# A change to a kernel

A Trainium2 kernel in raw Bass. Each change is traced through the code before it is run; then its result is given, and at the end why.

## The inputs

From the reference program:

~~~python
D_MODEL = 2048
BATCH = 1
SEQ = 256
DEPTH = 1
GRID_W = 64
CTX_LEN = 256
N_MIXERS = 2
S5_GROUP = 16
S5_GROUPS = D_MODEL // S5_GROUP
S5_STATE = 64
S5_DT_MIN = 0.001
S5_DT_MAX = 0.1
HG_HEADS = 16
HG_DK = D_MODEL // HG_HEADS
HG_DV = D_MODEL // HG_HEADS
HG_CHUNK = 32
MLP_HIDDEN = 4 * D_MODEL
NORM_EPS = 1e-6
DEPTH_2 = 2
CONV_DIM = D_MODEL // 2
CONV_GROUPS = 8
CONV_GROUP_DIM = CONV_DIM // CONV_GROUPS
CONV_WIDTH = 31
CONV_PAD = (CONV_WIDTH - 1) // 2
SGU_DIM = D_MODEL // 2
SGU_HEADS = 8
SGU_HEAD_DIM = SGU_DIM // SGU_HEADS
CHUNK = 128
IN_DIM = 2 * CONV_DIM + 2 * SGU_DIM
MIX_DIM = CONV_DIM + SGU_DIM
FNET_GROUPS = 8
FNET_GROUP_DIM = D_MODEL // FNET_GROUPS
D_FF = ((8 * D_MODEL + 3 * 256 - 1) // (3 * 256)) * 256
N_EVEN = (DEPTH_2 + 1) // 2
N_ODD = DEPTH_2 // 2
RMS_EPS = 1e-6
LN_EPS = 1e-5
_first_inputs = second_inputs
_narrow_inputs = second_inputs
_drawn_inputs = setup_inputs
def setup_inputs(seed=0):
    out = dict(first_inputs(seed))
    for name, value in second_inputs(seed + 1).items():
        if name != "x":
            out[name + "_2"] = value
    return out
def setup_inputs(seed=0):
    import zlib
    import numpy as np
    out = dict(_drawn_inputs(seed))
    spreads = {}
    factors = {}
    for name, (base, spread) in spreads.items():
        noise = np.random.default_rng([zlib.crc32(name.encode()), seed]).standard_normal(out[name].shape)
        drawn = base * np.exp(spread * noise) if base else spread * noise
        out[name] = __import__('jax').numpy.asarray(drawn.astype(out[name].dtype))
    for name, factor in factors.items():
        out[name] = (out[name] * factor).astype(out[name].dtype)
    return out
~~~

## The kernel

This version passes the check below. Parts that the changes do not touch are left out, as marked.

~~~python
from contextlib import ExitStack
import numpy as np
import concourse.bass as bass
from concourse import mybir
F32 = mybir.dt.float32
F32R = mybir.dt.float32r
I32 = mybir.dt.int32
ALU = mybir.AluOpType
ACT = mybir.ActivationFunctionType
AX = mybir.AxisListType
P = 128
D = 2048
KT = D // P
TOK = 256
# ... lines 15 to 21 left out
UK, UN = 4, 512
SLOTS = 4
NT = UN // P
HALF = TOK // 2 + 1
EPS = 1e-6
LN_EPS = 1e-5
ds = bass.ds
def dft_tables():
    n = np.arange(TOK)
    ang = 2.0 * np.pi * ((n[:, None] * n[None, :]) % TOK) / TOK
    cos, sin = np.cos(ang) / np.sqrt(TOK), np.sin(ang) / np.sqrt(TOK)
    channels = [t[dt * P:(dt + 1) * P, 0:HALF] for t in (cos, sin) for dt in range(2)]
    odd = -sin[0:P]
    odd[0] = cos[P]
    sign = -np.ones((P, 1))
# ... lines 37 to 45 stand in the diff
    sel_c = np.zeros((P, 2, P // 2), np.float32)
    for g in range(P):
        sel_g[g, g % 2, g // 2] = 1.0
    for r in range(P):
        g, h = divmod(r, GRP)
        sel_c[r, g % 2, (g // 2) * GRP + h] = 1.0
    eye = np.tile(np.eye(GRP, dtype=np.float32), (GT, 1))
    eye_c = np.tile(np.eye(NCH, dtype=np.float32), (P // NCH, 1))
    group = np.repeat(np.eye(GT, dtype=np.float32), GRP, axis=0)
    spread = np.tile(np.eye(GRP, dtype=np.float32), (GT, L))
    return np.concatenate([sel_g.reshape(P, P), sel_c.reshape(P, P), eye, eye_c, group, spread], axis=1)
# ... lines 57 to 64 left out
def two_layer_kernel(nc, a, out):
    ctx = ExitStack()
    with ctx:
        def sem(name):
            return ctx.enter_context(nc.semaphore(name))
        size_of = {F32: 4, F32R: 4, I32: 4}
        class Region:
            def __init__(self, start, end):
                self.at, self.end = start, end
            def __call__(self, name, shape, dt=F32):
                n = size_of[dt] * int(np.prod(shape[1:]))
                t = nc.alloc_sbuf_tensor_at(name, shape, dt, offset=self.at)
                self.at += (n + 31) // 32 * 32
                assert self.at <= self.end, (name, self.at - self.end)
                return t
        KB = 1024
        whole = Region((nc.sbuf_base + 63) // 64 * 64, nc.sbuf_usable_end)
# ... lines 82 to 89 stand in the diff
        work_at = whole.at
        cols, at = {}, 0
        for name, n in [("b_mod", 64), ("mix_post", 16), ("mlp_pre", 16), ("mlp_post", 16), ("s5_d", 16),
                        ("mix_g", 32), ("ffn_g", 32), ("final_g", 16), ("fnet_b", 16), ("dw_b", 8),
                        ("cln_g", 8), ("cln_b", 8), ("sln_g", 8), ("sln_b", 8), ("dw_w", 248)]:
# ... lines 95 to 97 left out
        s5 = Region(work_at, whole.end)
# ... lines 99 to 132 left out
        adarow = s5("adarow", [P, UN])
# ... lines 134 to 160 left out
        w_hi = gm("w_hi", [P, SLOTS, UK * UN], F32R)
        w_lo = gm("w_lo", [P, SLOTS, UK * UN], F32R)
# ... lines 163 to 167 left out
        tmp = gm("tmp", [P, 2, NT, TOK])
        rs = gm("rs", [P, 2, TOK])
# ... lines 170 to 177 left out
        QZ = 8 * KB
        wsr = Region(hid_at + QZ, hid_at + QZ + 4 * KB)("wsr", [P, 8, P])
        wst = Region(hid_at + QZ + 4 * KB, hid_at + 2 * QZ)("wst", [P, 8, P])
        vt = Region(hid_at + 3 * QZ, y_at)("vt", [P, 2, 8, P])
        W_CONV, PAD = 31, 15
        CONV_POOL = 2
        pad_w = TOK + 2 * PAD
        conv_in = Region(y_at, y_at + 16 * KB)("conv_in", [P, 8, pad_w])
        conv_sq = Region(y_at, y_at + QZ)("conv_sq", [P, 8, TOK])
        sgub = Region(y_at + 15 * KB, y_at + 16 * KB)("sgub", [8, P])
# ... lines 188 to 192 left out
        acc = ctx.enter_context(nc.psum_tensor("acc", [P, 8, 512], F32))
        ps = [acc[:, i, :] for i in range(8)]
# ... lines 195 to 248 left out
        REST = FF % (KT * P) // UN
# ... lines 250 to 253 left out
        w_ab_in, w_ab_out, w_fnet = wv(a["ab_w_in_2"][0]), wv(a["ab_w_out_2"][0]), wv(a["fnet_w_out_2"][0])
# ... lines 255 to 258 left out
        AB_IN = (MLP[0] + 32 * MLP_PARTS, MLP[1] + 8 * MLP_PARTS)
        AB_OUT = (AB_IN[0] + 32, AB_IN[1] + 8)
        FFN0 = (AB_OUT[0] + 16, AB_OUT[1] + 4)
        FFN_UNITS, FFN_BLOCKS = 48 * FULL + 8 * REST + 4 * REST, 12 * FULL + 2 * REST + 4
        FNET = (FFN0[0] + FFN_UNITS, FFN0[1] + FFN_BLOCKS)
        FFN1 = (FNET[0] + 16, FNET[1] + 4)
        UNITS, BLOCKS = FFN1[0] + FFN_UNITS, FFN1[1] + FFN_BLOCKS
        HID0, HID1 = 4 * MLP_PARTS, 4 * MLP_PARTS + 4 * FULL + REST
        CH = 4
# ... lines 268 to 284 stand in the diff
            def __init__(self, n, block, post, gain, shift, sq, to_xin):
                self.n, self.block, self.post, self.gain, self.shift = n, block, post, gain, shift
                self.sq, self.to_xin = sq, to_xin
                self.xn = NCK * [0, 1, 3, 5].index(n)
                self.x0 = X_SEAM.get(n)
# ... lines 290 to 300 left out
        def GEMM_SP(sp):
            def unit(u, slot, src, k, col, early=None):
                if early is not None and early < SLOTS:
                    sp.wait_ge(ada_unit, ADA_UNITS - SLOTS + early + 1)
                else:
                    sp.wait_ge(lo_ready, u - (SLOTS - 1))
                sp.dma_start(raw[:, slot, :, :], src[:, ds(k * UK, UK), ds(col, UN)]).then_inc(raw_ready[slot], 16)
            def block_(u, src, col, k0=0):
                for k in range(4):
                    unit(u + k, k, src, k0 + k, col)
            for k in range(4):
                unit(k, k, w_glu, k, 0, early=k)
            block_(4, w_glu, D)
# ... lines 314 to 317 left out
            def glu(i):
                block_(8 * i, w_glu, i * UN)
                block_(8 * i + 4, w_glu, i * UN + D)
            with sp.Fori(1, 4) as i:
                glu(i)
            with sp.Fori(0, MLP_PARTS) as q:
                with sp.Fori(0, 4) as i:
                    block_(32 * q + (4 * i + MLP[0]), w_in, q * (4 * UN) + i * UN)
                with sp.Fori(0, 4) as i:
                    block_(32 * q + (4 * i + (MLP[0] + 16)), w_out, i * UN, q * 4)
            with sp.Fori(0, 2) as i:
                block_(8 * i + AB_IN[0], w_ab_in, i * UN)
                block_(8 * i + (AB_IN[0] + 4), w_ab_in, i * UN + D // 2)
            with sp.Fori(0, 4) as i:
                block_(4 * i + (AB_IN[0] + 16), w_ab_in, i * UN + D)
            sp.wait_ge(conv_in_ready, 1)
# ... lines 334 to 341 stand in the diff
                        block_(48 * q + (8 * i + base), w_gate[l], q * (4 * UN) + i * UN)
                        block_(48 * q + (8 * i + (base + 4)), w_up[l], q * (4 * UN) + i * UN)
                    with sp.Fori(0, 4) as i:
                        block_(48 * q + (4 * i + (base + 32)), w_down[l], i * UN, q * 4)
                b2 = base + 48 * FULL
                with sp.Fori(0, REST) as i:
                    block_(8 * i + b2, w_gate[l], i * UN + FULL * 4 * UN)
                    block_(8 * i + (b2 + 4), w_up[l], i * UN + FULL * 4 * UN)
                b3 = b2 + 8 * REST
                for v in range(4 * REST):
                    unit(b3 + v, v % SLOTS, w_down[l], 4 * FULL + v % REST, v // REST * UN)
            ffn(0, FFN0[0])
            block_(FNET[0], w_fnet, 0)
            sp.wait_ge(x_rs, 3)
            sp.dma_start(dft[:, :], a["c_dft"]).then_inc(dft_in, 16)
            with sp.Fori(1, 4) as i:
                block_(4 * i + FNET[0], w_fnet, i * UN)
            ffn(1, FFN1[0])
            for t in range(4):
                dh, th = divmod(t, 2)
                sp.wait_ge(final_sb, t + 1)
                sp.dma_start(out[0, th * P:(th + 1) * P, dh * (D // 2):(dh + 1) * (D // 2)],
# ... lines 364 to 370 stand in the diff
                    pe.wait_ge(folded, blk - 1)
                for k in range(units):
                    slot = (slot0 + k) % SLOTS
                    if ready is not None:
                        ready(k)
                    pe.wait_ge(lo_ready, u + (k + 1))
# ... lines 377 to 388 stand in the diff
            def hid_from(part):
                return lambda k: pe.wait_ge(hid_ready, part + (k + 2))
            def seam(s):
                pe.wait_ge(folded, s.block - 1)
                if s.post:
                    for c in range(NCK):
                        pe.wait_ge(y_sq, NCK * s.n + c + 1)
                        for k in range(CH * c, CH * (c + 1)):
                            ins = pe.matmul(ps[0][:, 0:TOK], ones, s.sq[:, k, :], start=(k == 0), stop=(k == KT - 1))
                    ins.then_inc(y_sum, 1)
                for c in range(NCK):
                    pe.wait_ge(x_sq, NCK * s.n + c + 1)
                    for k in range(CH * c, CH * (c + 1)):
                        ins = pe.matmul(ps[1][:, 0:TOK], ones, s.sq[:, k, :], start=(k == 0), stop=(k == KT - 1))
                ins.then_inc(x_sum, 1)
            def mixer():
                pe.wait_ge(folded, AB_OUT[1])
                pe.wait_ge(sgu_in, 32)
# ... lines 407 to 444 stand in the diff
                def channels(g):
                    pe.wait_ge(f_even, g // 2 + 1)
                    if g >= 2:
                        pe.wait_ge(f1_sb, g - 1)
                    o = ps[2 * (g % 2)]
                    for dt in range(2):
                        pe.matmul(o[:, 0:HALF], hf[:, 2 * g + dt, 0:P], dft_c[:, dt, :], start=(dt == 0), stop=(dt == 1))
                    for dt in range(2):
                        pe.matmul(o[:, TOK:TOK + HALF], odd[:, 2 * g + dt, :], dft_c[:, 2 + dt, :],
                                  start=(dt == 0), stop=False, skip_group_check=True)
                    for dt in range(2):
                        ins = pe.matmul(o[0:1, TOK:TOK + HALF], hf[:, 2 * g + dt, P:P + 1], dft_c[:, dt, :],
                                        start=False, stop=(dt == 1), skip_group_check=True)
                    ins.then_inc(f1_done, 1)
                def tokens(g):
# ... lines 460 to 462 left out
                    for k in range(2):
                        o = ps[4 + g % 2][:, k * TOK:(k + 1) * TOK]
                        for t in range(2):
                            ins = pe.matmul(o, tmp[:, g % 2, t, k * P:(k + 1) * P], dft_t[:, t, :], start=(t == 0), stop=(t == 1))
# ... lines 467 to 472 left out
            def ffn(base, n, hid0):
                u0, b0 = base
                def sum_of_squares():
                    pe.wait_ge(x_red, n)
                    for part in range(2):
                        ins = pe.matmul(ps[4][:, 0:TOK], ones, conv_tmp[:, part, :], start=(part == 0), stop=(part == 1))
                    ins.then_inc(x_sum, 1)
                def gate_up(u, blk):
                    block_(u, blk, 0, hid)
                    block_(u + 4, blk + 1, 1, hid)
                def down(q):
                    with pe.Fori(0, 2) as i:
                        for j in range(2):
                            block_(48 * q + (8 * i + (u0 + 32 + 4 * j)), 12 * q + (2 * i + (b0 + 8 + j)), j, xin,
                                   hid_from(4 * q + hid0))
                block_(u0, b0, 0, hid, xin_from(X_SEAM[n]), between=sum_of_squares)
                pe.wait_ge(x_ms, n + 1)
                block_(u0 + 4, b0 + 1, 1, hid)
                with pe.Fori(1, 4) as i:
                    gate_up(8 * i + u0, 2 * i + b0)
                down(0)
                with pe.Fori(1, FULL) as q:
                    with pe.Fori(0, 4) as i:
# ... lines 496 to 498 left out
                with pe.Fori(0, REST) as i:
                    gate_up(8 * i + u1, 2 * i + b1)
                u2, b2 = u1 + 8 * REST, b1 + 2 * REST
                for c in range(4):
                    block_(u2 + REST * c, b2 + c, c % 2, xin, hid_from(hid0 + 4 * FULL), REST, REST * c % SLOTS)
            def transpose_x_rows(b):
# ... lines 505 to 507 left out
                for k in range(8):
                    for t in range(2):
                        o = ps[4 * (1 - b) + k // 2]
                        ins = pe.transpose(o[:, k % 2 * TOK + t * P:k % 2 * TOK + (t + 1) * P],
                                           x_rows[:, t, (8 * b + k) * P:(8 * b + k + 1) * P], ident)
# ... lines 513 to 516 left out
            for b in range(8):
                if b in (3, 4):
                    pe.wait_ge(x_turned, b - 2)
                block_(4 * b, b, b % 2, xin, z_from if b == 0 else None,
                       between=(lambda b=b: transpose_x_rows(b - 2)) if b in (2, 3) else None)
            seam(SEAMS[0])
            with pe.Fori(0, MLP_PARTS) as q:
                with pe.Fori(0, 2) as i:
                    for j in range(2):
                        block_(32 * q + (8 * i + (MLP[0] + 4 * j)), 8 * q + (2 * i + (MLP[1] + j)), j, xin, xin_from(X_SEAM[0]))
                with pe.Fori(0, 2) as i:
                    for j in range(2):
                        block_(32 * q + (8 * i + (MLP[0] + 16 + 4 * j)), 8 * q + (2 * i + (MLP[1] + 4 + j)), j, hid, hid_from(4 * q))
            seam(SEAMS[1])
            with pe.Fori(0, 4) as i:
# ... lines 532 to 540 stand in the diff
            with pe.Fori(0, 2) as i:
                for j in range(2):
                    block_(8 * i + (FNET[0] + 4 * j), 2 * i + (FNET[1] + j), j, xin,
                           lambda k: pe.wait_ge(f_lo, 2 * (k + 1)))
            ffn(FFN1, 4, HID1)
            seam(SEAMS[5])
            for t in range(4):
                dh, th = divmod(t, 2)
                for k in range(8):
                    pe.wait_ge(xn_ready, SEAMS[5].xn + 2 * dh + k // 4 + 1)
                    ins = pe.transpose(ps[2 * t + k // 4][:, k % 4 * P:(k % 4 + 1) * P], hf[:, 8 * dh + k, th * P:(th + 1) * P], ident)
                ins.then_inc(final_tr, 1)
        def first_high_parts(act, slots):
            for slot in slots:
                act.wait_ge(raw_ready[slot], 16 * (ADA_UNITS // SLOTS + 1))
                act.activation(w_hi[:, slot, :], raw[:, slot, :, :].rearrange("p k n -> p (k n)"), ACT.Copy).then_inc(hi_ready, 1)
        def first_low_parts(dve, slots):
            for slot in slots:
                dve.wait_ge(hi_ready, slot + 1)
                dve.tensor_tensor(w_lo[:, slot, :], raw[:, slot, :, :].rearrange("p k n -> p (k n)"),
                                  w_hi[:, slot, :].bitcast(F32), ALU.subtract).then_inc(lo_ready, 1)
        def GEMM_ACT(act):
            def split_unit(u, slot, dma, early=False):
                act.wait_ge(raw_ready[slot], dma)
                if not early:
                    act.wait_ge(pe_unit, u - (SLOTS - 1))
                act.activation(w_hi[:, slot, :], raw[:, slot, :, :].rearrange("p k n -> p (k n)"), ACT.Copy).then_inc(hi_ready, 1)
            ADA_DMA = ADA_UNITS // SLOTS
            def split(grp, early=False, slots=range(SLOTS)):
                for slot in slots:
                    split_unit(4 * grp + slot, slot, 16 * grp + 16 * (ADA_DMA + 1), early)
            def seam(s):
                if s.post:
                    for c in range(NCK):
                        act.wait_ge(*((y_added, c + 2) if s.n == 0 else (folded, s.block - NCK + c + 1)))
                        act.activation(s.sq[:, CH * c:CH * (c + 1), :], y[:, CH * c:CH * (c + 1), :], ACT.Square).then_inc(y_sq, 1)
                    act.wait_ge(y_ms, s.n + 1)
                    act.activation(rs[:, 0, :], rs[:, 0, :], ACT.Sqrt).then_inc(y_root, 1)
# ... lines 579 to 581 left out
                act.activation(rs[:, 1, :], rs[:, 1, :], ACT.Sqrt).then_inc(x_root, 1)
                if s.to_xin:
                    for c in range(NCK):
                        act.wait_ge(xn_ready, s.xn + c + 1)
                        if s.shift:
                            for k in range(CH * c, CH * (c + 1)):
# ... lines 588 to 590 left out
                        act.activation(xin[:, CH * c:CH * (c + 1), 0:TOK], hf[:, CH * c:CH * (c + 1), :], ACT.Copy).then_inc(xin_hi, 1)
            def join_raw(n, grp, blk):
                gain, k0 = RAW_GAIN[n], X_SEAM[n]
                for c in range(NCK):
                    split(grp + 1 + c)
                    act.wait_ge(folded, blk + c + 1)
                    for k in range(CH * c, CH * (c + 1)):
                        ins = act.activation(hid[:, k, 0:TOK], xr[:, k, :], ACT.Identity, scale=gain(k))
                    ins.then_inc(xin_hi, 1)
                    act.activation(y[:, CH * c:CH * (c + 1), :], xr[:, CH * c:CH * (c + 1), :], ACT.Square).then_inc(x_sq, 1)
                act.wait_ge(x_ms, n + 1)
                act.activation(rs[:, 1, :], rs[:, 1, :], ACT.Sqrt).then_inc(x_root, 1)
            def hidden(blk, chunk, half, dst):
                act.wait_ge(folded, blk + 1)
                act.activation(dst[:, ds(CH * chunk, CH) if not isinstance(chunk, int) else slice(CH * chunk, CH * (chunk + 1)), 0:TOK],
                               tmp[:, half], ACT.Copy).then_inc(hid_hi, 1)
            def square_x(s, c):
                act.wait_ge(*((x_new, NCK * s.n + c + 1) if s.post else (folded, s.block - NCK + c + 1)))
                act.activation(s.sq[:, CH * c:CH * (c + 1), :], xr[:, CH * c:CH * (c + 1), :], ACT.Square).then_inc(x_sq, 1)
            def ffn(base, s):
                g0, b0 = base[0] // 4, base[1]
                def gate_up(grp, blk, chunk):
                    split(grp + 1)
                    act.wait_ge(folded, blk + 1)
                    act.activation(tmp[:, 0], tmp[:, 0], ACT.Silu).then_inc(gate_act, 1)
# ... lines 616 to 634 left out
            def copy_x(b):
                act.wait_ge(x_rows_tr, b + 1)
                act.activation(xr[:, 8 * b:8 * b + 8, :].rearrange("p k t -> p (k t)"),
                               acc[:, 4 * (1 - b):4 * (1 - b) + 4, :].rearrange("p b n -> p (b n)"), ACT.Copy).then_inc(x_turned, 1)
            act.wait_ge(z_lo, KT)
            act.wait_ge(ada_done, 1)
            for i in range(4):
                for g in (2 * i + 1, 2 * i + 2):
# ... lines 643 to 646 left out
                    if g == 2 * i + 2:
# ... lines 648 to 650 left out
                        act.activation(tmp[:, 1], sums[1], ACT.Sigmoid).then_inc(folded, 1)
# ... lines 652 to 654 left out
            with act.Fori(0, MLP_PARTS) as q:
                with act.Fori(0, 2) as i:
                    for j in range(2):
# ... lines 658 to 660 left out
                        act.activation(tmp[:, j], sums[j], ACT.Relu).then_inc(relu_done, 1)
                        hidden(8 * q + (2 * i + (MLP[1] + j)), 2 * i + j, j, hid)
                with act.Fori(0, 4) as i:
# ... lines 664 to 666 left out
            for j in range(8):
                split(G + 1 + j)
                if j in (0, 2):
                    continue
                place, func = {1: (8, ACT.Sigmoid), 3: (12, ACT.Sigmoid)}.get(j, (4 * j, ACT.Gelu))
                act.wait_ge(pe_unit, AB_IN[0] + 4 * j + 4)
                act.wait_ge(folded, AB_IN[1] + j)
# ... lines 674 to 701 stand in the diff
            for g in range(9):
                if g < 8:
                    act.wait_ge(f1_done, g + 1)
                    if g >= 2:
                        act.wait_ge(f2_done, g - 1)
                    src, dst = ps[2 * (g % 2)], tmp[:, g % 2, 0:2, :]
                    act.activation(dst[:, :, 0:HALF], src.rearrange("p (a t) -> p a t", a=2)[:, :, 0:HALF], ACT.Copy)
                    act.activation(dst[:, 0, HALF:TOK], src[:, P - 1:0:-1], ACT.Copy)
                    act.activation(dst[:, 1, HALF:TOK], src[:, TOK + P - 1:TOK:-1], ACT.Identity, scale=dft_sign).then_inc(f1_sb, 1)
                if g:
                    act.wait_ge(f2_done, g)
                    act.activation(xin[:, 2 * g - 2:2 * g, 0:TOK], ps[4 + (g - 1) % 2].rearrange("p (k t) -> p k t", k=2), ACT.Copy).then_inc(f_hi, 1)
# ... lines 714 to 716 left out
            for t in range(4):
                act.wait_ge(final_tr, t + 1)
                act.activation(out_rows[:, t, :], acc[:, 2 * t:2 * t + 2, :].rearrange("p b n -> p (b n)"), ACT.Copy).then_inc(final_sb, 1)
        def GEMM_DVE(dve):
            MUL, ADD, SUB = ALU.mult, ALU.add, ALU.subtract
            def split(grp, slots=range(SLOTS)):
                for slot in slots:
                    dve.wait_ge(hi_ready, 4 * grp + (slot + 1))
                    dve.tensor_tensor(w_lo[:, slot, :], raw[:, slot, :, :].rearrange("p k n -> p (k n)"),
                                      w_hi[:, slot, :].bitcast(F32), SUB).then_inc(lo_ready, 1)
            def fold(units_done, half, dst):
                dve.wait_ge(pe_unit, units_done)
                dve.tensor_copy(dst, sums[half]).then_inc(folded, 1)
            def fold_into(units_done, blk, half, dst):
                dve.wait_ge(pe_unit, units_done)
                dve.wait_ge(folded, blk)
                dve.tensor_tensor(dst, dst, sums[half], ADD).then_inc(folded, 1)
            def chunk(c):
                return slice(CH * c, CH * (c + 1)) if isinstance(c, int) else ds(CH * c, CH)
            def rest(dst, src, k, done):
                return dve.tensor_tensor(dst[:, k, TOK:2 * TOK], src, dst[:, k, 0:TOK].bitcast(F32), SUB).then_inc(done, 1)
            def rsqrt(n, src, part, ms, root, done, width, eps):
                dve.tensor_scalar(rs[:, part, :], src, 1.0 / width, eps, MUL, ADD).then_inc(ms, 1)
                dve.wait_ge(root, n)
                dve.reciprocal(rs[:, part, :], rs[:, part, :]).then_inc(done, 1)
                dve.wait_ge(done, n)
            def seam(s):
                n = s.n
                if s.post:
                    dve.wait_ge(y_sum, n + 1)
                    rsqrt(n + 1, ps[0][:, 0:TOK], 0, y_ms, y_root, y_rs, D, EPS)
                    for c in range(NCK):
                        for k in range(CH * c, CH * (c + 1)):
                            ins = dve.scalar_tensor_tensor(y[:, k, :], y[:, k, :], s.post(k), rs[:, 0, :], MUL, MUL)
                        ins.then_inc(y_normed, 1)
                        dve.wait_ge(y_normed, NCK * n + c + 1)
                        dve.tensor_tensor(xr[:, chunk(c), :], xr[:, chunk(c), :], y[:, chunk(c), :], ADD).then_inc(x_new, 1)
                dve.wait_ge(x_sum, n + 1)
                rsqrt(n + 1, ps[1][:, 0:TOK], 1, x_ms, x_root, x_rs, D, EPS)
                for c in range(NCK + 1):
# ... lines 757 to 760 left out
                    if c and s.to_xin:
                        dve.wait_ge(xin_hi, s.x0 + c)
                        rest(xin, hf[:, chunk(c - 1), :], chunk(c - 1), xin_ready)
            def fourier(s):
# ... lines 765 to 767 left out
                def even_odd(c):
# ... lines 769 to 773 left out
                    dve.tensor_tensor(odd[:, chunk(c), 1:P], low, high, SUB).then_inc(f_odd, 1)
# ... lines 775 to 787 left out
            def join_raw(n, units, blk, bias):
                gain, grp = RAW_GAIN[n], units // 4
                for c in range(NCK):
                    split(grp + 1 + c, range(SLOTS if c < NCK - 1 else SLOTS - 1))
                    if bias:
                        dve.wait_ge(pe_unit, units + 4 * c + 4)
                        dve.wait_ge(folded, blk + c)
# ... lines 795 to 801 left out
                    dve.wait_ge(xin_hi, X_SEAM[n] + c + 1)
                    for k in range(CH * c, CH * (c + 1)):
                        ins = dve.scalar_tensor_tensor(hid[:, k, TOK:2 * TOK], xr[:, k, :], gain(k), hid[:, k, 0:TOK].bitcast(F32), MUL, SUB)
                    ins.then_inc(xin_ready, 1)
# ... lines 806 to 811 left out
            def ffn(base, s, hid0, gate0):
# ... lines 813 to 815 left out
                def gate_up(grp, blk, n, gate, c):
# ... lines 817 to 819 left out
                    dve.wait_ge(folded, blk)
                    dve.tensor_tensor(tmp[:, 0], sums[0], rstd, MUL).then_inc(folded, 1)
                    split(grp + 2, (0,))
                    dve.wait_ge(gate_act, gate + 1)
                    dve.tensor_tensor(tmp[:, 0], tmp[:, 0], rstd, MUL).then_inc(scaled, 1)
# ... lines 825 to 827 left out
                    dve.tensor_tensor(tmp[:, 1], sums[1], tmp[:, 0], MUL).then_inc(folded, 1)
# ... lines 829 to 856 left out
            with dve.Fori(0, 4) as i:
# ... lines 858 to 862 left out
                dve.tensor_tensor(y[:, chunk(i), :], tmp[:, 0], tmp[:, 1], MUL).then_inc(y_added, 1)
# ... lines 864 to 867 left out
            with dve.Fori(0, MLP_PARTS) as q:
                with dve.Fori(0, 2) as i:
                    for j in range(2):
# ... lines 871 to 874 left out
                        dve.scalar_tensor_tensor(tmp[:, j], sums[j], 0.0, tmp[:, j], ALU.max, MUL).then_inc(folded, 1)
                        hidden(n, 2 * i + j, j, hid)
                dve.wait_ge(y_zero, 1)
                with dve.Fori(0, 2) as i:
                    for j in range(2):
                        split(8 * q + (2 * i + (G + 5 + j)))
                        fold_into(32 * q + (8 * i + (MLP[0] + 20 + 4 * j)), 8 * q + (2 * i + (MLP[1] + 4 + j)), j, y[:, chunk(2 * i + j), :])
            seam(SEAMS[1])
            G = AB_IN[0] // 4
            def convolve(tiles, first, last):
                if first == 0:
                    for k in tiles:
                        dve.tensor_scalar(z[:, k, :], conv_in[:, k, 0:TOK], par[:, cols["dw_w"] + k:cols["dw_w"] + k + 1],
                                          par[:, cols["dw_b"] + k:cols["dw_b"] + k + 1], MUL, ADD).then_inc(conv_dve, 1)
                    first = 1
                before = (4 - CONV_POOL) * W_CONV if tiles[0] > CONV_POOL else 0
                with dve.Fori(first, last) as w:
                    for n, k in enumerate(tiles):
                        x, c = conv_in[:, k, ds(w, TOK)], par[:, ds(8 * w + (cols["dw_w"] + k), 1)]
                        dve.wait_ge(conv_dve, len(tiles) * w + (before + n + 1 - len(tiles)))
                        dve.scalar_tensor_tensor(z[:, k, :], x, c, z[:, k, :], MUL, ADD).then_inc(conv_dve, 1)
            first_half, second_half = range(CONV_POOL, 4), range(4, 8)
            for j in range(8):
# ... lines 898 to 901 left out
                if j == 2:
                    dve.wait_ge(conv_in_ready, 1)
                    dve.wait_ge(pad_zero, 1)
                    convolve(first_half, 0, 16)
                if j == 3:
                    convolve(first_half, 16, W_CONV)
                if j == 4:
                    dve.wait_ge(folded, AB_IN[1] + 4)
# ... lines 910 to 949 stand in the diff
            dve.wait_ge(f2_done, 8)
            join_raw(4, FNET[0], FNET[1], pcol("fnet_b"))
            ffn(FFN1, SEAMS[5], HID1, HID1 - HID0)
            seam(SEAMS[5])
        def GEMM_POOL(pool):
# ... lines 955 to 965 left out
            for w in range(W_CONV):
                for k in range(CONV_POOL):
                    x, c = conv_in[:, k, w:w + TOK], par[:, cols["dw_w"] + 8 * w + k:cols["dw_w"] + 8 * w + k + 1]
                    if w == 0:
                        pool.tensor_scalar(z[:, k, :], x, c, par[:, cols["dw_b"] + k:cols["dw_b"] + k + 1],
                                           ALU.mult, ALU.add).then_inc(conv_pool, 1)
                    else:
                        pool.wait_ge(conv_pool, step - 1)
                        pool.tensor_scalar(conv_tmp[:, step % 2, :], x, c, None, ALU.mult).then_inc(conv_mul, 1)
                        pool.wait_ge(conv_mul, step + 1 - CONV_POOL)
                        pool.tensor_tensor(z[:, k, :], z[:, k, :], conv_tmp[:, step % 2, :], ALU.add).then_inc(conv_pool, 1)
# ... lines 977 to 980 left out
        BLOCK_COL = {MOD[b][v]: (1 - v) * D + b * UN for b in range(4) for v in range(2)}
        BLOCK_COL.update({m: 2 * D + n * UN for n, m in enumerate(ADA)})
        def ada_units(queue, m, units=range(UK)):
            col = BLOCK_COL[m]
            for k in units:
                if m:
                    queue.wait_ge(ada_unit, 4 * m + (k - 3))
                queue.dma_start(raw[:, k, :, :], w_mod[:, k * UK:(k + 1) * UK, col:col + UN]).then_inc(raw_ready[k], 16)
        @block.sync
        def _(sp):
            sp.dma_start(consts[:, :], a["c_main"]).then_inc(const_in, 16)
# ... lines 992 to 999 left out
            def load_xs(half):
                for s in range(2):
                    sp.dma_start(xs[s * NCH:(s + 1) * NCH, :, :], xch[s][:, 4 * half:4 * half + 4, :]).then_inc(xs_in, 16)
# ... lines 1003 to 1046 left out
        def _(pe):
# ... lines 1048 to 1053 left out
            pe.transpose(ps[7][:, 0:2 * KT], crow[:, :], ident[0:2 * KT, 0:2 * KT]).then_inc(cond_tr, 1)
            def transpose_parameters():
# ... lines 1056 to 1058 left out
                pe.transpose(ps[7][:, 0:3 * KT], prows[0:3 * KT, 4, :], ident[0:3 * KT, 0:3 * KT]).then_inc(par_tr, 1)
# ... lines 1060 to 1221 left out
        def _(act):
# ... lines 1223 to 1231 left out
            act.activation(cond[:, :, 47:49], ps[7][:, 0:2 * KT].rearrange("p (q k) -> p k q", q=2), ACT.Copy).then_inc(cond_ready, 1)
# ... lines 1233 to 1250 left out
            def copy_adarow(n, m):
# ... lines 1252 to 1254 left out
                act.activation(adarow[:, :], ps[0][:, :], ACT.Copy).then_inc(ada_sb, 1)
            def square_x(half):
                act.wait_ge(xs_in, 32 * (half + 1))
                for j in range(4):
                    act.activation(xs[:, j, :], xs[:, j, :], ACT.Square, accum_out=rstd_x[:, 4 * half + j:4 * half + j + 1]).then_inc(xs_sq, 1)
# ... lines 1260 to 1264 left out
            def copy_lam_powers(n):
                if n:
                    act.wait_ge(e_sb, 4 * n)
                act.activation(ps[5][:, 256:400].rearrange("p (r b m) -> p r b m", r=2, b=CB), lp[:, :, n * CB:(n + 1) * CB, :], ACT.Copy).then_inc(lpp_sb, 1)
            def copy_r8(n):
                act.activation(r8[:, :, 1:2 * NCH], r8all[:, n * CB:(n + 1) * CB].unsqueeze(2).broadcast_to([P, CB, 2 * NCH - 1]), ACT.Copy).then_inc(r8_sb, 1)
            def copy_e(n):
                if n:
                    act.wait_ge(v_done, n)
                for q in range(4):
                    act.wait_ge(e_tr, 4 * n + (q + 1))
                    act.activation(ew[:, :, :, :].rearrange("p r b m -> p (r b m)")[:, q * 512:(q + 1) * 512],
                                   ps[3 + 2 * (q % 2)], ACT.Copy).then_inc(e_sb, 1)
            def copy_modulation(b):
                act.wait_ge(ada_col, b + 1)
                act.wait_ge(c_sel, (1, 3, 6, 8)[b])
                act.activation(mraw[:, b, :], ps[3][:, 256:272], ACT.Copy).then_inc(mod_raw, 1)
            def copy_spread(n):
                act.wait_ge(mod_tr, n + 1)
                act.wait_ge(c_sel, min(n + 2, KT))
                act.activation(modt[:, :], ps[3][:, 288:320], ACT.Copy).then_inc(mod_t, 1)
# ... lines 1286 to 1313 left out
            def copy_output(n):
                act.wait_ge(z_tr, n + 1)
                act.activation(xin[:, n:n + 1, 0:TOK].rearrange("p o (c i) -> p (o i) c", i=L),
                               ps[7][:, 256:512].rearrange("p (i c) -> p i c", i=L), ACT.Copy).then_inc(z_hi, 1)
# ... lines 1318 to 1327 left out
            act.activation(par2[:, :], ps[7][:, 0:3 * KT], ACT.Copy).then_inc(par_sb, 1)
# ... lines 1329 to 1335 left out
            act.activation(rstd_x[:, :], rstd_x[:, :], ACT.Sqrt).then_inc(rstd_root, 1)
# ... lines 1337 to 1387 left out
        def _(dve):
# ... lines 1389 to 1403 left out
            dve.tensor_copy(arow[:, 2, :].rearrange("r (s p) -> r s p", s=2),
                            ldt[:, :].unsqueeze(2).broadcast_to([P, 2, NST])).then_inc(ldt_wide, 1)
# ... lines 1406 to 1555 left out
            def modulation(c, b):
# ... lines 1557 to 1565 left out
                tt(mrhs[:, 4 * b:4 * b + 4, :].rearrange("p n (c g) -> p (n c) g", g=GT),
                   mcol[:, :, :, :].rearrange("p n a q -> p (n a q)").unsqueeze(2).broadcast_to([P, 16, GT]),
                   group.unsqueeze(1).broadcast_to([P, 16, GT]), MUL).then_inc(mod_sb, 1)
            def finish(n):
                dve.wait_ge(z_hi, n + 1)
                vw = lambda v: v.rearrange("p o (c i) -> p (o i) c", i=L)
                tt(vw(xin[:, n:n + 1, TOK:2 * TOK]), ps[7][:, 256:512].rearrange("p (i c) -> p i c", i=L),
                   vw(xin[:, n:n + 1, 0:TOK].bitcast(F32)), SUB).then_inc(z_lo, 1)
# ... lines 1574 to 1585 left out
            dve.reciprocal(rstd_x[:, :], rstd_x[:, :]).then_inc(rstd_ready, 1)
# ... lines 1587 to 1746 left out
    arrays.update(c_main=main_consts(), c_s5=s5_consts(), c_dft=dft_tables())
# ... lines 1748 to 1754 left out
~~~

## The check

Each version is built for the chip and then run in the instruction-level simulator with its race detector on. The run must end, and the outputs must be finite and agree with the reference within bounds. A version can fail by a data race, a semaphore race, a deadlock, NaN or inf, wrong values, a read of memory that it has not written, or a refusal by the build. The simulator fills memory that was never written with NaN and refuses most reads of bytes that still belong to an earlier tile.

## Change 1, to the kernel above

~~~diff
--- before.py
+++ after.py
@@ -37,9 +37,10 @@
     sign[0] = 1.0
     return np.ascontiguousarray(np.concatenate(channels + [cos[0:P], odd, sign], axis=1)).astype(np.float32)
 def main_consts():
-    c = np.zeros((P, 2 * P), np.float32)
+    c = np.zeros((P, 2 * P + 16), np.float32)
     c[:, :P] = np.eye(P)
-    c[:, P:] = 1.0
+    c[:, P:2 * P] = 1.0
+    c[:, 2 * P + 7] = 1.0
     return c
 def s5_consts():
     sel_g = np.zeros((P, 2, P // 2), np.float32)
@@ -82,8 +83,9 @@
         raw = whole("raw", [P, SLOTS, UK, UN])
         xin_at = whole.at
         xin = whole("xin", [P, KT, 2 * TOK], F32R)
-        consts = whole("consts", [P, 2 * P])
+        consts = whole("consts", [P, 2 * P + 16])
         ident, ones = consts[:, 0:P], consts[:, P:2 * P]
+        one_column = [consts[:, 2 * P + 7 - k:2 * P + 15 - k] for k in range(8)]
         par = whole("par", [P, 4 * P])
         ada = whole("ada", [P, 4 * KT])
         rstd_x = whole("rstd_x", [64, L])
@@ -268,17 +270,18 @@
         NCK = KT // CH
         X_SEAM = {0: 0, 1: NCK, 2: 3 * NCK, 4: 4 * NCK}
         X_MIX = 2 * NCK
+        MIX_ORDER = (2, 3, 0, 1)
         (hi_ready, lo_ready, pe_unit, x_turned, folded, gate_act, relu_done, hid_hi, hid_ready, y_added, y_zero, x_rows_in,
          x_rows_tr, coef_ready, xin_hi, xin_ready, y_sq, y_sum, y_ms, y_root, y_rs, y_normed, x_new, x_sq, x_sum,
          x_ms, x_root, x_rs, xn_ready, xn_shifted, pad_zero, conv_in_ready, conv_in2_ready, conv_dve,
-         conv_pool, conv_mul, conv_mean, conv_centred, conv_sqd, conv_var, conv_ms, conv_root, conv_rs, conv_normed,
+         conv_pool, conv_mul, conv_mean, conv_centred, conv_sqd, conv_var, conv_ms, conv_root, conv_rs, conv_bc, conv_normed,
          conv_out, v_mean, v_mu, v_centred, v_sqd, v_var, v_ms, v_root, v_rs, v_scaled, v_out, v_tr,
          v_sb, sgu_in, ws_tr, ws_sb, mixed, gated, dft_in, f1_done, f1_sb, f2_done, f_hi, f_lo, f_odd, f_even, final_tr, final_sb,
          x_red, scaled, out_done) = (sem(n) for n in """
             hi_ready lo_ready pe_unit x_turned folded gate_act relu_done hid_hi hid_ready y_added y_zero x_rows_in x_rows_tr
             coef_ready xin_hi xin_ready y_sq y_sum y_ms y_root y_rs y_normed x_new x_sq x_sum x_ms x_root x_rs
             xn_ready xn_shifted pad_zero conv_in_ready conv_in2_ready conv_dve conv_pool conv_mul conv_mean
-            conv_centred conv_sqd conv_var conv_ms conv_root conv_rs conv_normed conv_out v_mean v_mu
+            conv_centred conv_sqd conv_var conv_ms conv_root conv_rs conv_bc conv_normed conv_out v_mean v_mu
             v_centred v_sqd v_var v_ms v_root v_rs v_scaled v_out v_tr v_sb sgu_in ws_tr ws_sb mixed gated dft_in
             f1_done f1_sb f2_done f_hi f_lo f_odd f_even final_tr final_sb x_red scaled out_done""".split())
         class Seam:
@@ -334,8 +337,9 @@
             sp.wait_ge(conv_in2_ready, 1)
             sp.dma_start(sgub[:, :], a["sgu_b_2"][0]).then_inc(sgu_in, 16)
             sp.dma_start(wsr[:, :, :], a["sgu_w_2"][0].rearrange("h p q -> p h q")).then_inc(sgu_in, 16)
-            with sp.Fori(0, 4) as i:
-                block_(4 * i + AB_OUT[0], w_ab_out, i * UN)
+            for i in range(4):
+                for k in range(4):
+                    unit(AB_OUT[0] + 4 * i + k, k, w_ab_out, MIX_ORDER[k], i * UN)
             def ffn(l, base):
                 with sp.Fori(0, FULL) as q:
                     with sp.Fori(0, 4) as i:
@@ -364,7 +368,7 @@
                              out_rows[:, t, :]).then_inc(out_done, 16)
             sp.wait_ge(out_done, 64)
         def GEMM_PE(pe):
-            def block_(u, blk, half, operand, ready=None, units=4, slot0=0, between=None):
+            def block_(u, blk, half, operand, ready=None, units=4, slot0=0, between=None, after=1, order=None):
                 if not isinstance(blk, int):
                     pe.wait_ge(folded, blk + (-1))
                 elif blk > 1:
@@ -377,12 +381,13 @@
                     for q in range(UK):
                         for n in range(NT):
                             w = slice(q * UN + n * P, q * UN + (n + 1) * P)
-                            o, kt = ps[4 * half + n][:, 0:TOK], UK * k + q
-                            pe.matmul(o, w_hi[:, slot, w], operand[:, kt, 0:TOK], start=(kt == 0), stop=False)
+                            o, kt = ps[4 * half + n][:, 0:TOK], UK * (order[k] if order else k) + q
+                            pe.matmul(o, w_hi[:, slot, w], operand[:, kt, 0:TOK], start=(k + q == 0), stop=False)
                             pe.matmul(o, w_hi[:, slot, w], operand[:, kt, TOK:2 * TOK], start=False, stop=False)
-                            ins = pe.matmul(o, w_lo[:, slot, w], operand[:, kt, 0:TOK], start=False, stop=(kt == UK * units - 1))
+                            ins = pe.matmul(o, w_lo[:, slot, w], operand[:, kt, 0:TOK], start=False,
+                                            stop=(k == units - 1 and q == UK - 1))
                     ins.then_inc(pe_unit, 1)
-                    if between is not None and k == 1:
+                    if between is not None and k == after:
                         between()
             def xin_from(base):
                 return lambda k: pe.wait_ge(xin_ready, base + k + 1)
@@ -407,38 +412,49 @@
                 for h in range(8):
                     ins = pe.transpose(ps[5 + h // 4][:, h % 4 * P:(h % 4 + 1) * P], wsr[:, h, :], ident)
                 ins.then_inc(ws_tr, 1)
+                for k in range(8):
+                    ins = pe.matmul(ps[4][:, 0:TOK], ones, z[:, 24 + k, :], start=(k == 0), stop=(k == 7))
+                ins.then_inc(v_mean, 1)
+                pe.wait_ge(v_sqd, 1)
+                for k in range(8):
+                    ins = pe.matmul(ps[7][:, 0:TOK], ones, tmp[:, k // 4, k % 4, :], start=(k == 0), stop=(k == 7))
+                ins.then_inc(v_var, 1)
+                def mixed_to(h, n):
+                    return ps[4 + h // 2][:, h % 2 * TOK + n * P:h % 2 * TOK + (n + 1) * P]
+                pe.wait_ge(ws_sb, 1)
+                pe.wait_ge(v_ms, 1)
+                for h in range(8):
+                    for n in range(2):
+                        pe.matmul(mixed_to(h, n), ident[0:8, h:h + 1].broadcast_to([8, P]), sgub[:, :],
+                                  start=True, stop=False, skip_group_check=True)
+                pe.wait_ge(v_out, 1)
+                for n in range(2):
+                    for h in range(8):
+                        ins = pe.transpose(ps[2 * n + h // 4][:, h % 4 * P:(h % 4 + 1) * P], z[:, 24 + h, n * P:(n + 1) * P], ident)
+                ins.then_inc(v_tr, 1)
+                pe.wait_ge(v_sb, 1)
                 pe.wait_ge(conv_dve, (8 - CONV_POOL) * W_CONV)
                 pe.wait_ge(conv_pool, CONV_POOL * W_CONV)
                 for k in range(8):
                     ins = pe.matmul(ps[k // 2][:, k % 2 * TOK:(k % 2 + 1) * TOK], ones, z[:, k, :], start=True, stop=True)
                 ins.then_inc(conv_mean, 1)
-                for k in range(8):
-                    ins = pe.matmul(ps[4][:, 0:TOK], ones, z[:, 24 + k, :], start=(k == 0), stop=(k == 7))
-                ins.then_inc(v_mean, 1)
+                for h in range(8):
+                    for n in range(2):
+                        ins = pe.matmul(mixed_to(h, n), vt[:, n, h, :], wst[:, h, :], start=False, stop=True, skip_group_check=True)
+                    if h % 4 == 3:
+                        ins.then_inc(mixed, 1)
                 pe.wait_ge(conv_sqd, 1)
                 for k in range(8):
-                    ins = pe.matmul(ps[k // 2][:, k % 2 * TOK:(k % 2 + 1) * TOK], ones, conv_sq[:, k, :], start=True, stop=True)
+                    ins = pe.matmul(ps[0][0:8, TOK:2 * TOK], one_column[k], conv_sq[:, k, :], start=(k == 0), stop=(k == 7))
                 ins.then_inc(conv_var, 1)
-                pe.wait_ge(v_sqd, 1)
+            def spread_conv_rstd():
+                pe.wait_ge(conv_rs, 1)
+                pe.wait_ge(gated, 2)
                 for k in range(8):
-                    ins = pe.matmul(ps[7][:, 0:TOK], ones, tmp[:, k // 4, k % 4, :], start=(k == 0), stop=(k == 7))
-                ins.then_inc(v_var, 1)
-                pe.wait_ge(v_out, 1)
-                pe.wait_ge(conv_ms, 1)
-                for n in range(2):
-                    for h in range(8):
-                        ins = pe.transpose(ps[2 * n + h // 4][:, h % 4 * P:(h % 4 + 1) * P], z[:, 24 + h, n * P:(n + 1) * P], ident)
-                ins.then_inc(v_tr, 1)
-                pe.wait_ge(ws_sb, 1)
-                def mixed_to(h, n):
-                    return ps[4 + h // 2][:, h % 2 * TOK + n * P:h % 2 * TOK + (n + 1) * P]
-                pe.wait_ge(v_sb, 1)
-                for h in range(8):
-                    for n in range(2):
-                        pe.matmul(mixed_to(h, n), ident[0:8, h:h + 1].broadcast_to([8, P]), sgub[:, :], start=True, stop=False)
-                        ins = pe.matmul(mixed_to(h, n), vt[:, n, h, :], wst[:, h, :], start=False, stop=True)
-                    if h % 4 == 3:
-                        ins.then_inc(mixed, 1)
+                    ins = pe.matmul(ps[4 + k // 2][:, k % 2 * TOK:(k % 2 + 1) * TOK], ident[0:8, k:k + 1].broadcast_to([8, P]),
+                                    rs[0:8, 1, :], start=True, stop=True)
+                    if k % 4 == 3:
+                        ins.then_inc(conv_bc, 1)
             def fourier():
                 pe.wait_ge(folded, FNET[1])
                 pe.wait_ge(dft_in, 16)
@@ -532,9 +548,11 @@
                 for j in range(2):
                     block_(8 * i + (AB_IN[0] + 4 * j), 2 * i + (AB_IN[1] + j), j, xin, xin_from(X_SEAM[1]))
             mixer()
-            with pe.Fori(0, 2) as i:
-                for j in range(2):
-                    block_(8 * i + (AB_OUT[0] + 4 * j), 2 * i + (AB_OUT[1] + j), j, xin, xin_from(X_MIX))
+            for b in range(4):
+                if b == 1:
+                    pe.wait_ge(conv_normed, 2)
+                block_(AB_OUT[0] + 4 * b, AB_OUT[1] + b, b % 2, xin, xin_from(X_MIX) if b == 0 else None,
+                       between=spread_conv_rstd if b == 0 else None, after=0, order=MIX_ORDER)
             ffn(FFN0, 2, HID0)
             seam(SEAMS[3])
             fourier()
@@ -674,28 +692,27 @@
                 act.activation(z[:, place:place + 4, :], sums[j % 2], func).then_inc(folded, 1)
             act.wait_ge(ws_tr, 1)
             act.activation(wst[:, :, :], acc[:, 5:7, :].rearrange("p b (h q) -> p (b h) q", q=P), ACT.Copy).then_inc(ws_sb, 1)
-            act.wait_ge(conv_centred, 1)
-            act.activation(conv_sq[:, :, :], z[:, 0:8, :], ACT.Square).then_inc(conv_sqd, 1)
             act.wait_ge(v_centred, 1)
             act.activation(tmp[:, :, :, :].rearrange("p a b t -> p (a b) t"), z[:, 24:32, :], ACT.Square).then_inc(v_sqd, 1)
             act.wait_ge(v_ms, 1)
             act.activation(rs[:, 0, :], rs[:, 0, :], ACT.Sqrt).then_inc(v_root, 1)
-            act.wait_ge(conv_ms, 1)
-            act.activation(conv_sq[:, :, :], conv_sq[:, :, :], ACT.Sqrt).then_inc(conv_root, 1)
             act.wait_ge(v_tr, 1)
             act.activation(vt[:, :, :, :].rearrange("p n h c -> p (n h c)"), acc[:, 0:4, :].rearrange("p b n -> p (b n)"), ACT.Copy).then_inc(v_sb, 1)
-            act.wait_ge(conv_normed, 1)
+            act.wait_ge(conv_centred, 1)
+            act.activation(conv_sq[:, :, :], z[:, 0:8, :], ACT.Square).then_inc(conv_sqd, 1)
             for c in range(2):
+                act.wait_ge(gated, c + 1)
+                act.activation(xin[:, CH * (c + 2):CH * (c + 3), 0:TOK], z[:, 16 + CH * c:16 + CH * (c + 1), :], ACT.Copy).then_inc(xin_hi, 1)
+            act.wait_ge(conv_ms, 1)
+            act.activation(rs[0:8, 1, :], rs[0:8, 1, :], ACT.Sqrt).then_inc(conv_root, 1)
+            for c in range(2):
+                act.wait_ge(conv_normed, c + 1)
                 for k in range(CH * c, CH * (c + 1)):
                     ins = act.activation(z[:, k, :], z[:, k, :], ACT.Silu, bias=par[:, cols["cln_b"] + k:cols["cln_b"] + k + 1],
                                          scale=par[:, cols["cln_g"] + k:cols["cln_g"] + k + 1])
                 ins.then_inc(conv_out, 1)
-            for c in range(2):
                 act.wait_ge(conv_out, c + 1)
                 act.activation(xin[:, CH * c:CH * (c + 1), 0:TOK], z[:, CH * c:CH * (c + 1), :], ACT.Copy).then_inc(xin_hi, 1)
-            for c in range(2):
-                act.wait_ge(gated, c + 1)
-                act.activation(xin[:, CH * (c + 2):CH * (c + 3), 0:TOK], z[:, 16 + CH * c:16 + CH * (c + 1), :], ACT.Copy).then_inc(xin_hi, 1)
             join_raw(2, AB_OUT[0] // 4, AB_OUT[1])
             ffn(FFN0, SEAMS[3])
             seam(SEAMS[3])
@@ -910,40 +927,50 @@
                     dve.tensor_tensor(conv_in[:, 4:8, PAD:PAD + TOK], z[:, 4:8, :], z[:, 12:16, :], MUL).then_inc(conv_in2_ready, 1)
                     dve.wait_ge(conv_in2_ready, 1)
                 if j >= 4:
-                    convolve(second_half, 7 * (j - 4), min(7 * (j - 3), 26))
-            convolve(second_half, 26, W_CONV)
+                    convolve(second_half, 7 * (j - 4), min(7 * (j - 3), 24))
             zc, zu, zv = z[:, 0:8, :], z[:, 16:24, :], z[:, 24:32, :]
             flat = "p k t -> p (k t)"
             lower = acc[:, 0:4, :].rearrange("p b n -> p (b n)")
             def wide(v):
                 return v.unsqueeze(1).broadcast_to([P, 8, TOK])
-            dve.wait_ge(conv_mean, 1)
-            dve.scalar_tensor_tensor(zc.rearrange(flat), lower, -1.0 / P, zc.rearrange(flat), MUL, ADD).then_inc(conv_centred, 1)
             dve.wait_ge(v_mean, 1)
             dve.tensor_scalar(rs[:, 1, :], ps[4][:, 0:TOK], 1.0 / (8 * P), None, MUL).then_inc(v_mu, 1)
             dve.wait_ge(v_mu, 1)
             dve.tensor_tensor(zv, zv, wide(rs[:, 1, :]), SUB).then_inc(v_centred, 1)
-            dve.wait_ge(conv_var, 1)
-            dve.tensor_scalar(conv_sq[:, :, :].rearrange(flat), lower, 1.0 / P, LN_EPS, MUL, ADD).then_inc(conv_ms, 1)
+            convolve(second_half, 24, 27)
             dve.wait_ge(v_var, 1)
-            rsqrt(1, ps[7][:, 0:TOK], 0, v_ms, v_root, v_rs, 8 * P, LN_EPS)
+            dve.tensor_scalar(rs[:, 0, :], ps[7][:, 0:TOK], 1.0 / (8 * P), LN_EPS, MUL, ADD).then_inc(v_ms, 1)
+            convolve(second_half, 27, 28)
+            dve.wait_ge(v_root, 1)
+            dve.reciprocal(rs[:, 0, :], rs[:, 0, :]).then_inc(v_rs, 1)
+            dve.wait_ge(v_rs, 1)
             dve.tensor_tensor(zv, zv, wide(rs[:, 0, :]), MUL).then_inc(v_scaled, 1)
             dve.wait_ge(v_scaled, 1)
             for k in range(8):
                 ins = dve.tensor_scalar(z[:, 24 + k, :], z[:, 24 + k, :], par[:, cols["sln_g"] + k:cols["sln_g"] + k + 1],
                                         par[:, cols["sln_b"] + k:cols["sln_b"] + k + 1], MUL, ADD)
             ins.then_inc(v_out, 1)
-            dve.wait_ge(conv_root, 1)
-            dve.reciprocal(conv_sq[:, :, :], conv_sq[:, :, :]).then_inc(conv_rs, 1)
-            dve.wait_ge(conv_rs, 1)
-            dve.tensor_tensor(zc, zc, conv_sq[:, :, :], MUL).then_inc(conv_normed, 1)
+            convolve(second_half, 28, W_CONV)
+            dve.wait_ge(conv_mean, 1)
+            dve.scalar_tensor_tensor(zc.rearrange(flat), lower, -1.0 / P, zc.rearrange(flat), MUL, ADD).then_inc(conv_centred, 1)
             for c in range(2):
                 dve.wait_ge(mixed, c + 1)
                 dve.tensor_tensor(z[:, 16 + CH * c:16 + CH * (c + 1), :].rearrange(flat), z[:, 16 + CH * c:16 + CH * (c + 1), :].rearrange(flat),
                                   acc[:, 4 + 2 * c:6 + 2 * c, :].rearrange("p b n -> p (b n)"), MUL).then_inc(gated, 1)
-            for c in range(4):
+            for c in range(2):
                 dve.wait_ge(xin_hi, X_MIX + c + 1)
-                rest(xin, z[:, CH * c:CH * (c + 1), :] if c < 2 else z[:, 8 + CH * c:8 + CH * (c + 1), :], chunk(c), xin_ready)
+                rest(xin, z[:, 16 + CH * c:16 + CH * (c + 1), :], chunk(2 + c), xin_ready)
+            dve.wait_ge(conv_var, 1)
+            dve.tensor_scalar(rs[0:8, 1, :], ps[0][0:8, TOK:2 * TOK], 1.0 / P, LN_EPS, MUL, ADD).then_inc(conv_ms, 1)
+            dve.wait_ge(conv_root, 1)
+            dve.reciprocal(rs[0:8, 1, :], rs[0:8, 1, :]).then_inc(conv_rs, 1)
+            for c in range(2):
+                dve.wait_ge(conv_bc, c + 1)
+                dve.tensor_tensor(z[:, CH * c:CH * (c + 1), :].rearrange(flat), z[:, CH * c:CH * (c + 1), :].rearrange(flat),
+                                  acc[:, 4 + 2 * c:6 + 2 * c, :].rearrange("p b n -> p (b n)"), MUL).then_inc(conv_normed, 1)
+            for c in range(2):
+                dve.wait_ge(xin_hi, X_MIX + c + 3)
+                rest(xin, z[:, CH * c:CH * (c + 1), :], chunk(c), xin_ready)
             join_raw(2, AB_OUT[0], AB_OUT[1], None)
             ffn(FFN0, SEAMS[3], HID0, 0)
             fourier(SEAMS[3])
~~~

### Trace

1. Hunks in order.
- `main_consts` and `consts` grow by 16 columns. Column 263 is 1.0, and `one_column[k]` is an 8-wide slice.
- `MIX_ORDER = (2, 3, 0, 1)` and the semaphore `conv_bc` are new.
- SP loads AB_OUT in `MIX_ORDER`.
- `block_` gains `after` and `order`; start and stop now follow k and q.
- `mixer` is reordered. Bias matmuls into ps[4..7] are hoisted, conv variance goes to `ps[0][0:8, TOK:2*TOK]`, and `spread_conv_rstd` writes ps[4..7].
- The AB_OUT blocks are unrolled.
- ACT and DVE are reordered to match, and `rs[0:8, 1, :]` holds the conv variance.

2. Constants. `one_column[k]` is columns 263-k to 270-k, and column 263 sits at index k. For k=0 that is 263..270, for k=7 it is 256..263, and the tensor ends at 272. Matmul k therefore puts the partition sum of `conv_sq[:, k]` in output row k and zeros elsewhere. Eight matmuls accumulate with start at k=0 only. The growth is 64 bytes per partition. The load `consts[:, :], a["c_main"]` matches in shape.

3. Weight order. SP puts K-chunk `MIX_ORDER[k]` in slot k, and PE uses `kt = UK * order[k] + q`, giving 8..11, 12..15, 0..3, 4..7. Start falls at k+q=0 and stop at k=3, q=3. With `order=None` the old conditions return, including units=REST blocks. DVE writes chunk 2, then 3, then 0, then 1 into `xin`, with `xin_ready` reaching X_MIX+1 to X_MIX+4 = 9 to 12, and block 0 waits for 9 to 12 in that order. This closes.

4. SGU operands. v_mean goes to ps[4] and v_var to ps[7]. ACT reads ps[5..6] for `wst`, so those accesses use different banks. Before the bias matmuls PE waits `ws_sb` and `v_ms`. `v_ms` follows the DVE reads of ps[4] and ps[7], so all four banks are free. Transposes into ps[0..3] wait `v_out`, and conv_mean waits `v_sb`. This closes for ordering.

5. Do the hoisted biases survive? PE first runs, for every h and n, `pe.matmul(mixed_to(h, n), ... start=True, stop=False, skip_group_check=True)`. Bank 4 receives (0,0), (0,1), (1,0), (1,1) in columns 0, 128, 256 and 384. Later come the `vt` matmuls with `start=False`. The Trainium skill's PSUM page says a first matmul clears the written-bits of the whole 2 KiB bank over its quadrants. After the fourth start in bank 4 only columns 384..511 have set bits. The vt matmul for (0,0) then overwrites, and the bias of three regions in four is lost. The removed code paired each bias with its product before the next start, so it did not meet this. Banks 5 to 7 repeat it. The result is finite but wrong by `sgub`. The values of `sgu_b_2` are left out, so the size of this error is not shown.

6. Conv statistics. `conv_centred` reads `lower`, banks 0..3, after conv_mean; ACT squares, and PE waits `conv_sqd` before writing bank 0. That order is closed. The reader is DVE: `dve.wait_ge(conv_var, 1)` and `dve.tensor_scalar(rs[0:8, 1, :], ps[0][0:8, TOK:2*TOK], ...).then_inc(conv_ms, 1)`.

7. What keeps PE off bank 0 until that read ends? After `conv_var` the next PE instructions are block 0 of AB_OUT, half 0. Its waits are `folded` at blk-1, `ready(0)` = `xin_ready` 9, and `lo_ready`. DVE makes `xin_ready` 9 in its first `rest(xin, ..., chunk(2 + c), xin_ready)`, before it waits for `conv_var` and reads ps[0]. The AB_OUT unit 0 split belongs to group AB_OUT[0]/4, ahead of the groups `grp + 1 + c` in `join_raw`, and its completion carries no `conv_ms`. Neither of the other waits needs `conv_ms`. The old `pe.wait_ge(conv_ms, 1)` in `mixer` is removed, and its nearest successor, `conv_rs`, is waited for only in `spread_conv_rstd`, called after unit 0 (`after=0`).

8. Sizes in time. Unit 0 is 4 x 4 x 3 = 48 matmuls, and q=0..3 each return to `ps[0][:, 0:TOK]` with three of them, on all 128 partitions. Meanwhile DVE does the second `rest` and then reads partitions 0..7, columns 256..511 of the same bank. The bytes are disjoint, but both lie in bank 0, quadrant 0. The same PSUM page says a TensorE write and a VectorE access on one bank and quadrant collide even at disjoint columns, and that the guard must be by bank and quadrant. No semaphore orders the pair.

9. Does the start at k+q=0 itself damage the variance? It clears bits, not data, so the stored values stay; the fault there is the unordered access alone.

10. Spread. It waits `conv_rs` and `gated` 2, so ps[4..7] have been read. `conv_bc` rises per two banks. Block 1 writes ps[4..7] after `conv_normed` 2. This closes.

11. Other counts. `convolve` runs w up to 24, then 24..27, 27..28 and 28..31, all 31 taps. `conv_dve` totals 6 x 31, as PE waits. `xin_hi` rises 9, 10 for the gate chunks and 11, 12 for conv, matching the DVE waits. No cycle: of `xin`, unit 0 needs only the gate half, and the spread needs `conv_rs`, which needs `conv_var`, issued earlier.

12. Two faults remain. The lost SGU bias shows only when outputs are compared, and depends on values not printed. The bank 0 access has no ordering on any schedule and would be met while the run is still going. The forecast is a PSUM bank conflict between block 0 and the `conv_ms` read, with wrong values as the next candidate.

Verdict before the run: it fails with a data race (chance of passing: 7 in 100).

### Result

The version failed with a data race.

~~~text
PsumBankConflict: PSUM bank conflict (core 0): DVE READ(acc) and the earlier PE WRITE(acc) both use PSUM bank 0, partitions 0-31, and nothing orders them: the earlier instruction is PE instruction #12020 and engine DVE is only synchronized with PE instructions through #12005.
Prior Instruction I-7606 :  PE Matmult out=[dt.float32@acc_set:[[4096, 128], [1, 256]]] in=[dt.float32r@xin_50_set+4608:[[8192, 128], [1, 256]], dt.float32r@w_lo_126_set+512:[[8192, 128], [1, 128]]] start_tensor_calc=False stop_tensor_calc=False tile_size=(128, 128) tile_position=(0, 0) 
Current Instruction I-20055 : DVE TensorScalarPtr wait:S[conv_var]>=1 out=[dt.float32@rs_131_set+256:[[512, 8], [1, 256]]] in=[dt.float32@acc_set+256:[[4096, 8], [1, 256]], 0.0078125, 0.00001] op0=AluOpType.mult reverse0=False op1=AluOpType.add reverse1=False apply_transpose=False is_tensor_scalar_addr=False is_scalar_tensor_tensor=False is_tensor_tensor_scan=False negate_second_output=False  update:S[conv_ms]++1
~~~

## Trying a fix

Steps 7 and 8 found it: the message's PE Matmult #12020 writes bank 0 in AB_OUT block 0, and its DVE TensorScalarPtr is the `conv_ms` read at `acc_set+256`. PE must wait for `conv_ms`. The patch also mends step 5's repeated starts, which lose SGU biases.

~~~diff
--- before.py
+++ after.py
@@ -427,5 +427,5 @@
                     for n in range(2):
                         pe.matmul(mixed_to(h, n), ident[0:8, h:h + 1].broadcast_to([8, P]), sgub[:, :],
-                                  start=True, stop=False, skip_group_check=True)
+                                  start=(h % 2 == 0 and n == 0), stop=False, skip_group_check=True)
                 pe.wait_ge(v_out, 1)
                 for n in range(2):
@@ -448,4 +448,5 @@
                     ins = pe.matmul(ps[0][0:8, TOK:2 * TOK], one_column[k], conv_sq[:, k, :], start=(k == 0), stop=(k == 7))
                 ins.then_inc(conv_var, 1)
+                pe.wait_ge(conv_ms, 1)
             def spread_conv_rstd():
                 pe.wait_ge(conv_rs, 1)
~~~

The wait holds block 0 until DVE has read bank 0. It closes no cycle: `conv_ms` needs only `conv_var`, `mixed` and the gate half's `xin_hi`, all fed by earlier PE work. One start per bank lets the other three biases overwrite cleared columns and keeps their bits for the `vt` products. The risks are the simulator's handling of such interleaved groups and a later unordered access in unprinted lines; both look small. Chance of passing: 84 in 100.

The patched version passed the check.

The run confirms that the patched version passes the check; it was not run on a chip. The wait cures the conflict and gives up unit 0's overlap with the second `rest` and the `conv_ms` read; the square root and reciprocal can still overlap. "PE must wait" is too strong: the variance could instead go to one of banks 4 to 7 once `gated` shows that DVE has read it; banks 1 to 3 would not do, since block 0 writes them too. "needs only" is false: DVE's earlier waits, such as `conv_mean` and `v_root`, come first. The bias hunk is not proven alone.

## Why change 1 failed

The deciding rule, in both the message and the Trainium skill's PSUM page, is that different engines are kept apart by bank and 32-partition quadrant. In the kernel before the change `pe.wait_ge(conv_ms, 1)` in `mixer` held PE back. By that page, accesses that overlap in time on a chip raise an error and can return wrong read data, so the outputs on a chip can be wrong. Not run.

The trace in hindsight. The forecast was right, and by the real cause. Step 7 decided it, and step 8 added the bank and quadrant rule; both hold.

The second fault, step 5's lost SGU bias, lies in matmuls that PE issues before the conflicting one; it shows in the outputs, which the failing result does not report. The patched version does not have it: `start=(h % 2 == 0 and n == 0)` clears each bank's bits once. Whether the loss alone would exceed the bounds is not run. Step 5 left the `sgu_b_2` values open as unprinted; the results do not settle them.

To carry over. When a reorder leaves a result in a PSUM bank, check that each later access to that bank and quadrant by an engine other than the result's reader is ordered before or after that reader, whatever columns it uses, especially where the old wait on that reader was removed.
